# A change to a kernel

A Trainium2 kernel in Tile. Each change is traced through the code before it is run; then its result is given, and at the end why.

## The inputs

From the reference program:

~~~python
D_MODEL = 1024
BATCH = 1
SEQ = 1024
DEPTH = 1
RET_HEADS = 4
RET_HEAD_DIM = 128
RET_WIDTH = RET_HEADS * RET_HEAD_DIM
RET_CHUNK = 128
ROPE_BASE = 10000.0
SGU_GROUPS = 4
SGU_GROUP_DIM = 128
SGU_WIDTH = SGU_GROUPS * SGU_GROUP_DIM
SGU_CHUNK = 128
MIX_WIDTH = RET_WIDTH + SGU_WIDTH
PROJ_WIDTH = 4 * RET_WIDTH + 2 * SGU_WIDTH
D_FF = 2816
CONV_WIDTH = 3
EPS = 1e-6
kernel_name = "hymba_style_retention_sgu_convffn"
_first_inputs = setup_inputs
_narrow_inputs = setup_inputs
_drawn_inputs = setup_inputs
def setup_inputs(seed: int = 0) -> dict:
    key = jax.random.key(seed)
    ks = jax.random.split(key, 16)
    f32 = jnp.float32
    nrm = lambda k, shape, scale: jax.random.normal(k, shape, f32) * scale
    return {
        "x": nrm(ks[0], (BATCH, SEQ, D_MODEL), 1.0),
        "mix_norm_g": 1.0 + nrm(ks[1], (DEPTH, D_MODEL), 0.01),
        "w_in": nrm(ks[2], (DEPTH, D_MODEL, PROJ_WIDTH), D_MODEL ** -0.5),
        "ret_norm_g": 1.0 + nrm(ks[3], (DEPTH, RET_WIDTH), 0.01),
        "sgu_ln_g": 1.0 + nrm(ks[4], (DEPTH, SGU_GROUPS, SGU_GROUP_DIM), 0.01),
        "sgu_ln_b": nrm(ks[5], (DEPTH, SGU_GROUPS, SGU_GROUP_DIM), 0.01),
        "sgu_w_s": nrm(ks[6], (DEPTH, SGU_GROUPS, SGU_CHUNK, SGU_CHUNK), SGU_CHUNK ** -0.5),
        "sgu_b_s": 1.0 + nrm(ks[7], (DEPTH, SGU_GROUPS, SGU_CHUNK), 0.01),
        "w_out": nrm(ks[8], (DEPTH, MIX_WIDTH, D_MODEL), MIX_WIDTH ** -0.5),
        "ffn_norm_g": 1.0 + nrm(ks[9], (DEPTH, D_MODEL), 0.01),
        "w_up": nrm(ks[10], (DEPTH, D_MODEL, 2 * D_FF), D_MODEL ** -0.5),
        "conv_w": nrm(ks[11], (DEPTH, CONV_WIDTH, 2 * D_FF), CONV_WIDTH ** -0.5),
        "conv_b": nrm(ks[12], (DEPTH, 2 * D_FF), 0.01),
        "w_down": nrm(ks[13], (DEPTH, D_FF, D_MODEL), D_FF ** -0.5),
        "final_norm_g": 1.0 + nrm(ks[14], (D_MODEL,), 0.01),
    }
def setup_inputs(seed=0):
    import zlib
    import numpy as np
    out = dict(_first_inputs(seed))
    spreads = {}
    factors = {'mix_norm_g': 5.241,
     'ret_norm_g': 8.0,
     'sgu_ln_g': 8.0,
     'sgu_ln_b': 8.0,
     'sgu_b_s': 8.0,
     'ffn_norm_g': 8.0,
     'conv_b': 8.0,
     'final_norm_g': 5.738}
    for name, (base, spread) in spreads.items():
        noise = np.random.default_rng([zlib.crc32(name.encode()), seed]).standard_normal(out[name].shape)
        drawn = base * np.exp(spread * noise) if base else spread * noise
        out[name] = __import__('jax').numpy.asarray(drawn.astype(out[name].dtype))
    for name, factor in factors.items():
        out[name] = (out[name] * factor).astype(out[name].dtype)
    return out
def setup_inputs(seed=0):
    out = dict(_narrow_inputs(seed))
    wider = {'ret_norm_g': 8.2,
     'sgu_ln_g': 11.4,
     'sgu_ln_b': 10.43,
     'sgu_b_s': 8.06,
     'ffn_norm_g': 5.55,
     'conv_b': 5.52,
     'final_norm_g': 6.42}
    for name, times in wider.items():
        mean = out[name].mean()
        out[name] = (mean + times * (out[name] - mean)).astype(out[name].dtype)
    return out
def setup_inputs(seed=0):
    import zlib
    import numpy as np
    out = dict(_drawn_inputs(seed))
    spreads = {}
    factors = {}
    for name, (base, spread) in spreads.items():
        noise = np.random.default_rng([zlib.crc32(name.encode()), seed]).standard_normal(out[name].shape)
        drawn = base * np.exp(spread * noise) if base else spread * noise
        out[name] = __import__('jax').numpy.asarray(drawn.astype(out[name].dtype))
    for name, factor in factors.items():
        out[name] = (out[name] * factor).astype(out[name].dtype)
    return out
~~~

## The kernel

This version passes the check below. Parts that the changes do not touch are left out, as marked.

~~~python
import math
from contextlib import ExitStack
import numpy as np
import concourse.bass as bass
import concourse.tile as tile
from concourse import mybir
from concourse._compat import with_exitstack
F32 = mybir.dt.float32
F32R = mybir.dt.float32r
AF = mybir.ActivationFunctionType
ALU = mybir.AluOpType
P = 128
D = 1024
S = 1024
KT = D // P
NCH = S // P
NH = 4
NG = 4
FF = 2816
FT = FF // P
HALF = 512
EPS = 1e-6
PAIR = (P, 2, HALF)
KH = FT // 2
NB = 4 * KH
def host_constants():
    f = np.float32
    half = P // 2
    inv = np.power(10000.0, -np.arange(half) / half).astype(f)
    ang = (np.arange(S, dtype=f)[:, None] * inv[None, :]).astype(f)
    cos, sin = np.cos(ang).astype(f), np.sin(ang).astype(f)
    cosT = np.concatenate([cos.T, cos.T], 0)
    sinT = np.concatenate([sin.T, -sin.T], 0)
    lg = np.log(f(1.0) - np.power(f(2.0), f(-5.0) - np.arange(NH, dtype=f))).astype(f)
    pos = np.arange(P, dtype=f)
    diff = pos[None, :] - pos[:, None]
    scale = f(P ** -0.5)
    dm = np.where(diff[None] >= 0, np.exp(lg[:, None, None] * np.maximum(diff, f(0))[None]), f(0)).astype(f)
    maskT = (dm * scale).transpose(1, 0, 2)
    kdec = (np.exp(lg[:, None] * (f(P) - f(1) - pos)[None]).astype(f) * scale).T
    qdec = np.exp(lg[:, None] * (pos + f(1))[None]).astype(f)
    cdec = np.exp(lg * f(P)).astype(f)
    tri = (pos[:, None] <= pos[None, :]).astype(f)
    return {
        "mq": np.ascontiguousarray(np.stack([maskT, np.broadcast_to(qdec[None], (P, NH, P))], 2).astype(f)),
        "rope": np.ascontiguousarray(np.stack([cosT, sinT], 1).astype(f)),
        "kdec": np.ascontiguousarray(kdec.astype(f)),
# ... lines 48 to 51 left out
HC = host_constants()
VEC = {"g1": (0, 8), "g2": (8, 8), "gf": (16, 8), "gr": (24, 4), "lng": (28, 4), "kdec": (32, 4), "cw": (36, 132), "cb": (168, 44)}
NVEC = 212
@with_exitstack
def decoder_layer(ctx, tc, io, out):
    nc = tc.nc
    cp = ctx.enter_context(tc.tile_pool(name="cp", bufs=1))
    up = ctx.enter_context(tc.tile_pool(name="up", bufs=38))
    hp = ctx.enter_context(tc.tile_pool(name="hp", bufs=4))
    wp = ctx.enter_context(tc.tile_pool(name="wp", bufs=3))
    sp = ctx.enter_context(tc.tile_pool(name="sp", bufs=2))
    pp = ctx.enter_context(tc.tile_pool(name="pp", bufs=4, space=bass.MemoryType.PSUM))
    dp = ctx.enter_context(tc.tile_pool(name="dp", bufs=1, space=bass.MemoryType.DRAM))
    def U(name, dt=F32, shape=(P, 1024)):
        return up.tile(list(shape), dt, tag="u", name=name)
    def H(name, shape=(P, 512)):
        return hp.tile(list(shape), F32, tag="h", name=name)
    def A(name):
        return pp.tile([P, HALF], F32, tag="acc", name=name, bufs=5)
    def M(name, shape=(P, 512)):
        return pp.tile(list(shape), F32, tag="sm", name=name, bufs=3)
    def W(name):
        return wp.tile([P, 8, P], F32, tag="w", name=name, bufs=4)
    vec = cp.tile([P, NVEC], F32, name="vec")
    ident = cp.tile([P, P], F32, name="ident")
    ones = cp.tile([P, P], F32, name="ones")
    tri = cp.tile([P, P], F32, name="tri")
    epst = cp.tile([P, 1], F32, name="epst")
    mhalf = cp.tile([P, 8], F32, name="mhalf")
    rc1 = cp.tile([P, 8], F32, name="rc1")
    def V(key, j=None):
        o, n = VEC[key]
        return vec[:, o:o + n] if j is None else vec[:, o + j:o + j + 1]
    hs = lambda t, h: t[:, h * HALF:(h + 1) * HALF]
    cut = lambda n: slice(n * P, (n + 1) * P)
    def split_w(src, name, tile=None, eng=None):
        n = src.shape[1]
        if tile:
            wh, wl = tile(name + "h"), tile(name + "l")
        else:
            wh = wp.tile([P, 8, P], F32R, tag="wh", name=name + "h")
            wl = wp.tile([P, 8, P], F32R, tag="wl", name=name + "l")
        nc.scalar.activation(wh[:, :n], src, AF.Copy)
        (eng or nc.vector).tensor_tensor(wl[:, :n], src, wh[:, :n].bitcast(F32), ALU.subtract)
        return wh, wl
    def split_dma(src, name):
        h, l = [wp.tile([P, 8, P], F32R, tag=f"w{x}", name=name + x) for x in "hl"]
        nc.gpsimd.dma_start(h, src)
        nc.scalar.activation(l, h.bitcast(F32), AF.Copy, scale=-1.0)
        nc.gpsimd.dma_start(l, src, accum_op=ALU.add)
        return h, l
    def load_w(src, name, n=KT, tile=None):
        w = W(name)
        nc.sync.dma_start(w[:, :n], src)
        return split_w(w[:, :n], name, tile)
    def split(src, name):
        h, l = U(name + "h", F32R, src.shape), U(name + "l", F32R, src.shape)
        nc.scalar.activation(h, src, AF.Copy)
        nc.vector.tensor_tensor(l, src, h.bitcast(F32), ALU.subtract)
        return h, l
    def mm(ps, w, r):
        wh, wl = w
        n = len(r)
        for k in range(n):
            rh, rl = r[k]
            for t, (a, b) in enumerate(((wh, rh), (wh, rl), (wl, rh))):
                a = a[k] if isinstance(a, list) else a[:, k]
                nc.tensor.matmul(ps, a, b, start=(k == 0 and t == 0), stop=(k == n - 1 and t == 2))
    def product(ps, w, r, start, part=None):
        wh, wl = w
        n = len(r)
        todo = [(wh, k, b) for k in range(n) for b in r[k]] + [(wl, k, r[k][0]) for k in range(n)]
        for i, (a, k, b) in list(enumerate(todo))[part or slice(None)]:
            nc.tensor.matmul(ps, a[:, k], b, start=(start and i == 0), stop=(i == 3 * n - 1), skip_group_check=not start)
    def UW(name):
        return U(name, F32, (P, 8, P))
    class Unit:
        def __init__(u, ws, R, name, tile=W, kh=4):
            u.wa, u.wb = ws
            u.kh = kh
            u.a = [u.wa[:, o:o + kh] for o in (0, kh)] if not isinstance(u.wa, list) else u.wa
            u.R, u.name, u.tile = R, name, tile
        def sub(u, o, a, b, op=ALU.subtract, eng=None):
            (eng or nc.vector).tensor_tensor(o, a, b, op)
        def prep(u, src, key, eng=None):
            h, l = split_w(src, u.name + key, eng=eng)
            return [(h[:, o:o + u.kh], l[:, o:o + u.kh]) for o in range(0, src.shape[1], u.kh)]
        def prep_a(u, eng=None):
            u.La = u.prep(u.wa, "a", eng)
        def sums_s(u, eng=None):
            k = u.kh
            u.s = s = u.tile(u.name + "s")[:, :2 * k]
            u.sub(s[:, :k], u.wb[:, :k], u.wb[:, k:], ALU.add, eng)
            u.sub(s[:, k:], s[:, :k], u.a[0], eng=eng)
        def split_s(u):
            u.Ls = u.prep(u.s, "b")
        def prep_s(u):
            u.sums_s()
            u.split_s()
        def sums_t(u, eng=None):
            k = u.kh
            u.t = t = u.tile(u.name + "t")[:, :2 * k]
            u.sub(t[:, k:], u.s[:, k:], u.a[1], eng=eng)
            u.sub(t[:, :k], u.a[0], u.wb[:, :k], eng=eng)
        def split_t(u):
            u.Lt = u.prep(u.t, "c")
        def prep_t(u):
            u.sums_t()
            u.split_t()
        def prep_b(u):
            u.Lb = u.prep(u.wb[:, u.kh:], "d")[0]
        def m1(u, bank=A):
            u.X = bank(u.name + "X")
            product(u.X, u.La[0], u.R["R11"], True)
        def n1(u):
            u.s1 = H(u.name + "p1")
            nc.scalar.activation(u.s1, u.X, AF.Copy)
        def m2(u):
            u.Z = A(u.name + "Z")
            product(u.Z, u.La[1], u.R["R21"], True)
        def n2(u):
            u.ra = U(u.name + "ra")
            u.sub(hs(u.ra, 0), u.Z, u.s1, ALU.add)
        def m5(u):
            u.Y = A(u.name + "Y")
            product(u.Y, u.Ls[0], u.R["T1"], True)
        def n5(u):
            u.s5 = H(u.name + "p5")
            nc.scalar.activation(u.s5, u.Y, AF.Copy, scale=-1.0)
        def m6(u):
            product(u.X, u.Ls[1], u.R["T2"], False)
        def n6(u):
            u.s6 = H(u.name + "p6")
            nc.scalar.activation(u.s6, u.X, AF.Copy)
        def m3(u):
            product(u.Y, u.Lt[1], u.R["R22"], False)
        def n3(u):
            u.sub(hs(u.ra, 1), u.s6, u.Y)
        def m7(u):
            product(u.X, u.Lt[0], u.R["T3"], False)
        def n7(u):
            u.rb = U(u.name + "rb")
            u.sub(hs(u.rb, 1), u.X, u.s5, ALU.add)
        def m4(u):
            product(u.X, u.Lb, u.R["T4"], False)
        def n4(u):
            nc.scalar.activation(hs(u.rb, 0), u.X, AF.Copy)
        def p(u, i, *k):
            getattr(u, f"m{i}")(*k)
            getattr(u, f"n{i}")()
    def load_pair(srcs, name, tile=W):
        ws = [tile(f"{name}w{j}")[:, :src.shape[1]] for j, src in enumerate(srcs)]
        for w, src in zip(ws, srcs):
            nc.sync.dma_start(w, src)
        return ws
    def finish(u):
        u.prep_s()
        u.p(5)
        u.p(6)
        u.prep_t()
        u.p(3)
        u.p(7)
        u.prep_b()
        u.p(4)
        return u.ra, u.rb
    def unit(srcs, R, name):
        u = Unit(load_pair(srcs, name), R, name)
        if name[0] == "u":
            h, l = split_dma(srcs[0], name + "a")
            u.La = [(h[:, o:o + 4], l[:, o:o + 4]) for o in (0, 4)]
        else:
            u.prep_a()
        u.p(1)
        u.p(2)
        return finish(u)
    def block(R, key, parts):
        R[key] = []
        for j, p in enumerate(parts):
            h, l = split(p, f"{key}{j}")
            R[key] += [(h[:, m], l[:, m]) for m in range(p.shape[1])]
    def sub2(eng, o, a, b):
        for j in range(2):
            eng.tensor_tensor(o[j], a[j], b[j], ALU.subtract)
    def both(us, *names):
        for n in names:
            for u in us:
                u.p(n) if isinstance(n, int) else getattr(u, n)()
    wk = [H(f"wk0{j}", (P, 4, P)) for j in range(2)]
    wq, wsv = W("wq0"), W("wsv0")
    wv, wg = UW("wv0"), UW("wg0")
    raw = [[U(f"x{half}{j}", F32, PAIR) for j in range(4)] for half in range(2)]
    r11, r21, r12, r22 = raw[0][:2], raw[0][2:], raw[1][:2], raw[1][2:]
    nc.vector.memset(ones, 1.0)
    nc.vector.memset(epst, EPS)
    nc.vector.memset(mhalf, -0.5)
    with tc.manual_schedule(engines={mybir.EngineType.SP}):
        def ldx(half, j):
            nc.sync.dma_start(raw[half][j], io["xT"][:, 2 * j:2 * j + 2, half * HALF:(half + 1) * HALF])
        nc.sync.dma_start(vec, io["vec"])
        nc.sync.dma_start(wk[0], io["w_in"][:, 4, :4])
        ldx(0, 0)
        ldx(0, 1)
        nc.sync.dma_start(wk[1], io["w_in"][:, 4, 4:])
        nc.sync.dma_start(wv, io["w_in"][:, 8])
        ldx(0, 2)
        ldx(0, 3)
        nc.sync.dma_start(wsv, io["w_in"][:, 20])
        ldx(1, 0)
        ldx(1, 1)
        nc.sync.dma_start(wq, io["w_in"][:, 0])
        ldx(1, 2)
        ldx(1, 3)
        nc.sync.dma_start(wg, io["w_in"][:, 12])
    R = {k: [] for k in ("R11", "R21", "T1", "T2", "R22", "T3", "T4")}
    def hi_lo(key, t, j=None):
        h, l = [U(f"{key}{len(R[key])}{i}", F32R, PAIR) for i in "hl"]
        if j is None:
            nc.scalar.activation(h, t, AF.Copy)
            nc.vector.tensor_tensor(l, t, h.bitcast(F32), ALU.subtract)
        else:
            for m in range(2):
                nc.scalar.activation(h[:, m], t[:, m], AF.Identity, scale=V("g1", 2 * j + m))
            for m in range(2):
                nc.vector.scalar_tensor_tensor(l[:, m], t[:, m], V("g1", 2 * j + m), h[:, m].bitcast(F32), ALU.mult, ALU.subtract)
        R[key] += [(h[:, m], l[:, m]) for m in range(2)]
    def hi_lo_dma(key, t):
        h, l = [U(f"{key}{len(R[key])}{i}", F32R, PAIR) for i in "hl"]
        nc.scalar.activation(h, t, AF.Copy)
        nc.scalar.activation(l, h.bitcast(F32), AF.Copy, scale=-1.0)
        nc.gpsimd.dma_start(l, t, accum_op=ALU.add)
        R[key] += [(h[:, m], l[:, m]) for m in range(2)]
    def gain(t, j):
        for m in range(2):
            nc.scalar.activation(t[:, m], t[:, m], AF.Identity, scale=V("g1", 2 * j + m))
    def combine(o, x, j, y, op=ALU.subtract):
        for m in range(2):
            nc.vector.scalar_tensor_tensor(o[:, m], x[:, m], V("g1", 2 * j + m), y[:, m], ALU.mult, op)
    a0, b0 = us = [Unit([wk, wq], R, "A0"), Unit([wv, wg], R, "B0", UW)]
    g0 = Unit([wsv, None], R, "G0")
    def split_a(u, j):
        h, l = split_w(u.a[j], f"{u.name}a{j}")
        u.La += [(h, l)]
    xn = []
    ss1 = sp.tile([P, 8], F32, tag="ss", name="ss1")
    def load_xn(a, b):
        for n in range(a, b):
            xn.append(U(f"xn{n}"))
            nc.sync.dma_start(xn[n], io["xN"][:, n])
    def squares(a, b):
        for n in range(a, b):
            nc.scalar.activation(xn[n], xn[n], AF.Square, accum_out=ss1[:, n:n + 1])
    with tc.manual_schedule(engines={mybir.EngineType.PE, mybir.EngineType.DVE, mybir.EngineType.Activation}):
        a0.La = []
        split_a(a0, 0)
        hi_lo("R11", r11[0], 0)
        hi_lo("R11", r11[1], 1)
        a0.m1()
        split_a(a0, 1)
        b0.prep_a()
        b0.m1()
        hi_lo("R21", r21[0], 2)
        a0.n1()
        hi_lo("R21", r21[1], 3)
        a0.m2()
        g0.prep_a()
        b0.n1()
        b0.m2()
        gain(r12[0], 0)
        combine(r11[0], r11[0], 0, r12[0])
        a0.n2()
        gain(r12[1], 1)
        g0.m1(M)
        hi_lo("T1", r11[0])
        combine(r11[1], r11[1], 1, r12[1])
        gain(r22[0], 2)
        b0.n2()
        a0.sums_s()
        hi_lo("T1", r11[1])
        g0.n1()
        g0.m2()
        gain(r22[1], 3)
        a0.split_s()
        hi_lo_dma("R22", r22[0])
        a0.m5()
        b0.sums_s()
        g0.n2()
        load_xn(0, 3)
        b0.split_s()
        for j in range(2):
            nc.vector.tensor_tensor(r11[j], r22[j], r11[j], ALU.add)
        a0.n5()
        hi_lo_dma("R22", r22[1])
        b0.m5()
        for j in range(2):
            hi_lo("T2", r11[j])
        b0.n5()
        a0.m6()
        a0.sums_t()
        b0.m6()
        a0.split_t()
        b0.sums_t()
        b0.split_t()
        g0.wb = W("G0w1")
        nc.sync.dma_start(g0.wb, io["w_in"][:, 16])
        for j in range(2):
            nc.vector.tensor_tensor(r12[j], r22[j], r12[j], ALU.subtract)
        a0.n6()
        b0.n6()
        a0.m3()
        b0.m3()
        hi_lo("T3", r12[0])
        hi_lo("T3", r12[1])
        a0.n3()
        a0.m7()
        for j in range(2):
            combine(r21[j], r21[j], 2 + j, r11[j])
        dh, dl = [wp.tile([P, 8, P], F32R, tag=f"w{x}", name="d" + x) for x in "hl"]
        for j, i in enumerate((0, 12)):
            nc.gpsimd.dma_start(dh[:, 4 * j:4 * j + 4], io["w_in"][:, i, 4:])
        nc.scalar.activation(dl, dh.bitcast(F32), AF.Copy, scale=-1.0)
        for j, i in enumerate((0, 12)):
            nc.gpsimd.dma_start(dl[:, 4 * j:4 * j + 4], io["w_in"][:, i, 4:], accum_op=ALU.add)
        a0.Lb, b0.Lb = [(dh[:, o:o + 4], dl[:, o:o + 4]) for o in (0, 4)]
        b0.n3()
        hi_lo("T4", r21[0])
        b0.m7()
        a0.n7()
        hi_lo("T4", r21[1])
        a0.m4()
        b0.n7()
        g0.sums_s()
        squares(0, 1)
        g0.split_s()
        b0.m4()
        a0.n4()
        squares(1, 2)
        g0.sums_t()
        g0.m5()
        b0.n4()
        squares(2, 3)
        g0.m6()
        g0.n5()
        g0.split_t()
        g0.n6()
    load_xn(3, NCH)
    rope = [U("cosR"), U("sinR")]
    nc.sync.dma_start(ident, io["ident"])
    for j in range(2):
        nc.sync.dma_start(rope[j], io["rope"][:, j])
    nc.sync.dma_start(tri, io["tri"])
    early = [(u.ra, u.rb) for u in us]
    def rstd_columns(ss, width, name):
        n = ss.shape[1]
        ms = sp.tile([P, 8], F32, tag="ms", name=name + "ms")
        nc.vector.tensor_scalar(ms[:, :n], ss, 1.0 / width, EPS, ALU.mult, ALU.add)
        rc = sp.tile([P, 8], F32, tag="rc", name=name + "rc")
        nc.gpsimd.tensor_tensor(rc[:, :n], ms[:, :n], mhalf[:, :n], ALU.pow)
        return rc
    squares(3, NCH)
    nc.vector.tensor_copy(rc1, rstd_columns(ss1, D, "r1"))
    rb1 = U("rb1")
    dg = U("dg", F32, (P, 8, P))
    nc.vector.tensor_tensor(dg, ident.unsqueeze(1).to_broadcast([P, 8, P]), rc1.unsqueeze(2).to_broadcast([P, 8, P]), ALU.mult)
    for half in range(2):
        ps = M(f"r1bc{half}")
        nc.tensor.matmul(ps, ones, dg[:, half * 4:(half + 1) * 4], start=True, stop=True)
        nc.scalar.activation(hs(rb1, half), ps, AF.Copy)
    for j in range(2):
        nc.vector.tensor_tensor(rope[j], rope[j], rb1, ALU.mult)
    mixd = dp.tile([P, 8, S], F32, name="mixd")
    chunks = lambda t: t.rearrange("p (n c) -> p n c", c=P)
    def rotate(t, b):
        nc.vector.tensor_tensor(b[0:64], t[64:128], rope[1][64:128], ALU.mult)
        nc.vector.tensor_tensor(b[64:128], t[0:64], rope[1][0:64], ALU.mult)
        nc.vector.tensor_tensor(t, t, rope[0], ALU.mult)
        nc.gpsimd.tensor_tensor(t, t, b, ALU.add)
    def small4(name, f, n=4):
        ps = M(name, (P, 4, P))
        for j in range(n):
            f(ps[:, j], j)
        return ps
    def mixed(half):
        cols = slice(half * HALF, (half + 1) * HALF)
        rows = [(0, 2), (4, 6), (2, 3), (6, 7)]
        ld = [U(f"mr{half}{a}", F32, (P, b - a, HALF)) for a, b in rows]
        for t, (a, b) in zip(ld, rows):
            nc.sync.dma_start(t, mixd[:, a:b, cols])
        res = []
        for t, (a, b) in zip(ld, rows):
            hi, lo = split(t, f"mx{half}{a}")
            res += [(hi[:, m], lo[:, m]) for m in range(b - a)]
        return res
    MIX = [0, 1, 4, 5, 2, 6, 3, 7]
    for h in range(NH):
        hc = sp.tile([P, 4, P], F32, tag="hc", name=f"hc{h}")
        nc.sync.dma_start(hc[:, 0:2], io["mq"][:, h])
        kT, qT = early[0] if h == 0 else unit([io["w_in"][:, 4 + h], io["w_in"][:, h]], R, f"A{h}")
        kn, sT = U(f"kn{h}", F32, (P, 8, P)), U(f"sT{h}", F32, (P, 8, P))
        rotate(kT, kn.rearrange("p a b -> p (a b)"))
        rotate(qT, sT.rearrange("p a b -> p (a b)"))
        for half in range(2):
            pk = small4(f"pk{h}{half}", lambda o, j: nc.tensor.transpose(o, kT[:, cut(half * 4 + j)], ident))
            nc.scalar.activation(kn[:, half * 4:half * 4 + 4], pk, AF.Identity, scale=V("kdec", h))
        for half in range(2):
            ps = small4(f"pS{h}{half}", lambda o, j: nc.tensor.matmul(o, kT[:, cut(half * 4 + j)], qT[:, cut(half * 4 + j)], start=True, stop=True))
            nc.vector.tensor_tensor(sT[:, half * 4:half * 4 + 4], ps, hc[:, 0].unsqueeze(1).to_broadcast([P, 4, P]), ALU.mult)
        qd = chunks(qT)
        nc.gpsimd.tensor_tensor(qd, qd, hc[:, 1].unsqueeze(1).to_broadcast([P, 8, P]), ALU.mult)
        vT, sg = early[1] if h == 0 else unit([io["w_in"][:, 8 + h], io["w_in"][:, 12 + h]], R, f"B{h}")
        v = chunks(vT)
        pv = [small4(f"pv{h}{half}", lambda o, j: nc.tensor.transpose(o, vT[:, cut(half * 4 + j)], ident)) for half in range(2)]
        for half in range(2):
            nc.vector.tensor_tensor(v[:, half * 4:half * 4 + 4], pv[half], rc1[:, half * 4:half * 4 + 4].unsqueeze(2).to_broadcast([P, 4, P]), ALU.mult)
        nc.vector.tensor_tensor(sg, sg, rb1, ALU.mult)
        nc.scalar.activation(sg, sg, AF.Silu)
        pkv = [small4(f"pkv{h}{half}", lambda o, j: nc.tensor.matmul(o, kn[:, half * 4 + j], v[:, half * 4 + j], start=True, stop=True), 4 - half) for half in range(2)]
        st = kn
        for n in range(NCH - 1):
            src = pkv[n // 4][:, n % 4]
            if n == 0:
                nc.vector.tensor_copy(st[:, 0], src)
            else:
                nc.vector.scalar_tensor_tensor(st[:, n], st[:, n - 1], HC["cdec"][h], src, ALU.mult, ALU.add)
        ss = sp.tile([P, 8], F32, tag="ss", name=f"oss{h}")
        def attend(n):
            def f(o, j):
                nc.tensor.matmul(o, sT[:, n + j], v[:, n + j], start=True, stop=(n + j == 0))
                if n + j:
                    nc.tensor.matmul(o, qd[:, n + j], st[:, n + j - 1], start=False, stop=True)
            return f
        pos = [small4(f"po{h}{half}", attend(half * 4)) for half in range(2)]
        for half, po in enumerate(pos):
            lo = half * 4
            on = sT[:, lo:lo + 4]
            for j in range(4):
                nc.scalar.activation(on[:, j], po[:, j], AF.Square, accum_out=ss[:, lo + j:lo + j + 1])
            rc = rstd_columns(ss[:, lo:lo + 4], P, f"o{h}{half}")
            nc.vector.tensor_tensor(on, po, rc[:, :4].unsqueeze(2).to_broadcast([P, 4, P]), ALU.mult)
            pt = small4(f"pt{h}{half}", lambda o, j: nc.tensor.transpose(o, on[:, j], ident))
            nc.vector.scalar_tensor_tensor(hs(sg, half), pt.rearrange("p a b -> p (a b)"), V("gr", h), hs(sg, half), ALU.mult, ALU.mult)
        if h < NH - 1:
            nc.sync.dma_start(mixd[:, h], sg)
        g = h
        ws, cb = hc[:, 2], hc[:, 3]
        nc.sync.dma_start(ws, io["wsT"][:, g])
        nc.gpsimd.tensor_tensor(ws, ws, tri, ALU.mult)
        lb = sp.tile([P, P], F32, tag="lb", name=f"lb{g}", bufs=1)
        nc.sync.dma_start(lb, io["lnb"][g].partition_broadcast(P))
        nc.sync.dma_start(cb, io["bs"][g].partition_broadcast(P))
        pc = M(f"pc{g}", (P, P))
        nc.tensor.matmul(pc, lb, ws, start=True, stop=True)
        nc.vector.tensor_tensor(cb, pc, cb, ALU.add)
        if g:
            svT, u = unit([io["w_in"][:, 20 + g], io["w_in"][:, 16 + g]], R, f"G{g}")
        else:
            for i in (3, 7):
                g0.p(i)
            g0.prep_b()
            g0.p(4)
            svT, u = g0.ra, g0.rb
        if g == NG - 1:
            mx = [mixed(0), None]
            direct = [split(sg, "mx3")]
        nc.vector.tensor_tensor(u, u, rb1, ALU.mult)
        nc.scalar.activation(u, u, AF.Gelu)
        sv = chunks(svT)
        pt = [small4(f"psv{g}{half}", lambda o, j: nc.tensor.transpose(o, svT[:, cut(half * 4 + j)], ident)) for half in range(2)]
        bst = sp.tile([P, 8, 6], F32, tag="bst", name=f"bst{g}")
        mv = sp.tile([P, 8, 2], F32, tag="mv", name=f"mv{g}")
        for n in range(NCH):
            nc.scalar.activation(sv[:, n], pt[n // 4][:, n % 4], AF.Gelu, scale=rc1[:, n:n + 1])
        for n in range(NCH):
            nc.vector.bn_stats(bst[:, n], sv[:, n])
            nc.vector.bn_aggr(mv[:, n], bst[:, n])
        rv = rstd_columns(mv[:, :, 1], 1.0, f"v{g}")
        for n in range(NCH):
            nc.vector.tensor_scalar(sv[:, n], sv[:, n], mv[:, n, 0:1], rv[:, n:n + 1], ALU.subtract, ALU.mult)
        if g == NG - 1:
            mx[1] = mixed(1)
        pm = [small4(f"pmx{g}{half}", lambda o, j: nc.tensor.matmul(o, sv[:, half * 4 + j], ws, start=True, stop=True)) for half in range(2)]
        for half in range(2):
            m = sv[:, half * 4:half * 4 + 4]
            nc.vector.scalar_tensor_tensor(m, pm[half], V("lng", g), cb.unsqueeze(1).to_broadcast([P, 4, P]), ALU.mult, ALU.add)
            (nc.gpsimd if g < NG - 1 else nc.vector).tensor_tensor(hs(u, half), hs(svT, half), hs(u, half), ALU.mult)
        if g < NG - 1:
            nc.sync.dma_start(mixd[:, 4 + g], u)
    class Norm:
        def __init__(u, parts, name):
            u.parts, u.name, u.n = parts, name, parts[0].shape[1]
        def columns(u):
            nb = u.n // P
            pc = M(u.name + "pc", (P, nb * len(u.parts)))
            for i, t in enumerate(u.parts):
                for j in range(nb):
                    nc.tensor.matmul(pc[:, i * nb + j:i * nb + j + 1], t[:, cut(j)], ones[:, :1], start=True, stop=True)
            rc = sp.tile([P, 8], F32, tag="rc", name=u.name + "rc")
            if len(u.parts) > 1:
                nc.vector.reduce_sum(rc[:, :nb], pc.rearrange("p (a b) -> p b a", b=nb), axis=mybir.AxisListType.X)
                pc = rc[:, :nb]
            nc.scalar.activation(rc[:, :nb], pc, AF.Sqrt, scale=1.0 / D, bias=epst)
            nc.vector.reciprocal(rc[:, :nb], rc[:, :nb])
            u.dg = H(u.name + "dg")[:, :u.n].rearrange("p (a b) -> p a b", b=P)
            nc.vector.tensor_tensor(u.dg, ident.unsqueeze(1).to_broadcast([P, nb, P]), rc[:, :nb].unsqueeze(2).to_broadcast([P, nb, P]), ALU.mult)
        def spread(u):
            u.rs = M(u.name)[:, :u.n]
            nc.tensor.matmul(u.rs, ones, u.dg, start=True, stop=True)
            return u.rs
    x2d = dp.tile([P, 8, S], F32, name="x2d")
    direct.append(split(u, "mx7"))
    for half in range(2):
        mx[half] += [tuple(hs(t, half) for t in d) for d in direct]
    R = {}
# ... lines 564 to 566 left out
    KEEP = (0, 1, 4, 5, 6, 7)
    ORDER = [6, 7, 4, 5, 2, 3]
    Ur = lambda name: U(name, F32R, (P, 8, P))
    class Out:
        def __init__(u, th, n):
            u.th, u.n, u.cols = th, n, slice(th * HALF, (th + 1) * HALF)
            u.w = wo.pop(n) if n in wo else load_w(io["w_out"][:, n], f"wo{th}{n}", tile=Ur if th == 0 and n in KEEP[2:] else None)
            if th == 0 and n in KEEP:
                wo[n] = u.w
            if n % 2 == 0:
                t = U(f"xr{th}{n}", F32, PAIR)
                nc.sync.dma_start(t, io["xT"][:, n:n + 2, u.cols])
                xr[th][n // 2] = t
        def product(u):
            u.ps = A(f"po{u.th}{u.n}")
            mm(u.ps, [[t[:, k] for k in MIX] for t in u.w], mx[u.th])
        def residual(u):
            u.y = xr[u.th][u.n // 2][:, u.n % 2]
            nc.vector.tensor_tensor(u.y, u.ps, u.y, ALU.add)
            if u.n % 2:
                nc.sync.dma_start(x2d[:, u.n - 1:u.n + 1, u.cols], xr[u.th][u.n // 2])
        def square(u):
            u.sq = sqs[u.th] if u.n == 0 else H(f"xq{u.th}{u.n}")
            nc.scalar.activation(u.sq, u.y, AF.Square)
        def add(u):
            if u.n:
                nc.vector.tensor_tensor(sqs[u.th], sqs[u.th], u.sq, ALU.add)
        def all(u):
            for f in (u.product, u.residual, u.square, u.add):
                f()
    def prescaled(th):
        return [U(f"nx{th}{j}", F32, PAIR) for j in range(4)]
    def prescale(nx, th, n):
        nc.scalar.activation(nx[n // 2][:, n % 2], xr[th][n // 2][:, n % 2], AF.Identity, scale=V("g2", n))
    def scale(eng, t, rs):
        eng.tensor_tensor(t, t, rs.unsqueeze(1).to_broadcast(list(PAIR)), ALU.mult)
    for th, n in [(0, 0), (0, 1), (1, 0), (1, 1)]:
        Out(th, n).all()
# ... lines 605 to 607 left out
    for n in range(8):
        prescale(nx0, 0, n)
    with tc.manual_schedule(engines={mybir.EngineType.PE}):
        Out(1, ORDER[0]).all()
        nr = Norm([sqs[0]], "r20")
# ... lines 613 to 615 left out
    for t in nx0:
        scale(nc.vector, t, rs)
    r11, r21 = nx0[:2], nx0[2:]
    block(R, "R11", r11)
    block(R, "R21", r21)
    for n in ORDER[2:3]:
        Out(1, n).all()
# ... lines 623 to 632 left out
    for n in [0, 1] + ORDER[:-2]:
        prescale(nx1, 1, n)
    r12, r22 = nx1[:2], nx1[2:]
    o1, o2 = outs[-2:]
    def sub(o, a, b):
        nc.vector.tensor_tensor(o, a, b, ALU.subtract)
    def block_of(key, parts):
        R[key] = []
        for j, t in enumerate(parts):
            h, l = split(t, f"{key}{j}")
            R[key] += [(h[:, m], l[:, m]) for m in range(2)]
    with tc.manual_schedule(engines={mybir.EngineType.PE, mybir.EngineType.DVE, mybir.EngineType.Activation}):
        o1.product()
        o1.residual()
        o1.square()
        prescale(nx1, 1, o1.n)
        o1.add()
        u0.prep_s()
        o2.product()
        o2.residual()
        o2.square()
        prescale(nx1, 1, o2.n)
        u1.sums_s()
        u0.X = A("u0X")
        product(u0.X, u0.La[0], R["R11"], True)
        nr = Norm([sqs[1], o2.sq], "r21")
        nr.columns()
        u0.Z = A("u0Z")
        product(u0.Z, u0.La[1], R["R21"], True, slice(0, 6))
        rs = nr.spread()
        product(u0.Z, u0.La[1], R["R21"], True, slice(6, 12))
        u1.split_s()
        u0.n1()
        for j in range(2):
            scale(nc.vector, r12[j], rs)
            sub(r11[j], r11[j], r12[j])
        u0.n2()
        u1.p(1)
        block_of("T1", r11)
        u1.p(2)
        for j in range(2):
            scale(nc.vector, r22[j], rs)
            nc.vector.tensor_tensor(r11[j], r22[j], r11[j], ALU.add)
        u2.p(1, M)
# ... lines 677 to 699 left out
    BLK = {k: i for i, k in enumerate(("R11", "R21", "R22", "T1", "T3", "T4", "T2"))}
    gbs = [dp.tile([P, 7, n, HALF], F32, name=f"gb{n}") for n in (KH - 1, 1)]
    halves = lambda t: t.rearrange("p (a b) -> p a b", b=HALF)
    class Taps:
        def __init__(u, r, i):
            u.r, u.i = r, i
        def last(u):
            u.t = U(f"cv{u.i}")
            nc.scalar.activation(u.t, u.r, AF.Identity, scale=V("cw", 88 + u.i), bias=V("cb", u.i))
        def tap(u, d):
            nc.vector.scalar_tensor_tensor(u.t[:, d:], u.r[:, :S - d], V("cw", 88 - 44 * d + u.i), u.t[:, d:], ALU.mult, ALU.add)
        def all(u):
            u.last()
            u.tap(1)
            u.tap(2)
            return u.t
    def silu(t):
        nc.scalar.activation(t, t, AF.Silu)
    def gate(i, a, b, eng=None):
        (eng or nc.vector).tensor_tensor(a, a, b, ALU.mult)
        g[i] = halves(a)
    g = {}
    def conv(ra, rb, i):
        a = Taps(ra, i).all()
        silu(a)
        gate(i, a, Taps(rb, FT + i).all())
    def blocks_of(j):
        e, o = g.pop(2 * j), g.pop(2 * j + 1)
        gb, j = gbs[j // (KH - 1)], j % (KH - 1)
        nc.gpsimd.dma_start(gb[:, 0, j], e[:, 0])
        nc.gpsimd.dma_start(gb[:, 1:3, j], o)
        for x, y, z in ((e[:, 0], e[:, 1], e[:, 0]), (e[:, 1], o[:, 1], e[:, 1]), (o[:, 1], o[:, 1], e[:, 0]), (o[:, 0], o[:, 0], o[:, 1])):
            nc.gpsimd.tensor_tensor(x, y, z, ALU.subtract)
        nc.gpsimd.dma_start(gb[:, 3:5, j], e)
        nc.gpsimd.dma_start(gb[:, 5:7, j], o)
    class Up(Unit):
        def __init__(u, i):
            u.i = i
            super().__init__(load_pair([io["w_up"][:, j] for j in (i, FT + i)], f"u{i}"), R, f"u{i}")
            u.prep_a()
    KEY = {1: "R11", 2: "R21", 5: "T1", 6: "T2", 7: "T3", 4: "T4", 3: "R22"}
    SEQ = [2, 1, 5, 6, 3, 7, 4]
    wd = io["w_down"]
    a1, a2, b1, b2 = [wd[:, i, j] for i in range(2) for j in range(2)]
    SRC = {1: [a1], 2: [a2], 4: [b2], 5: [b1, b2], 6: [a1], 3: [a2], 7: [a1, b1]}
# ... lines 745 to 749 left out
        src = gbs[0][:, BLK[KEY[i]], 2 * j:2 * j + 2] if n == 2 else gbs[1][:, BLK[KEY[i]]]
# ... lines 751 to 760 left out
    def last_act(i, x):
        e = U(f"g{i}e", F32R, PAIR)
        nc.scalar.activation(e[:, 0], x, AF.Copy)
        nc.vector.tensor_tensor(e[:, 1], x, e[:, 0].bitcast(F32), ALU.subtract)
        act[i].append((e[:, 0], e[:, 1]))
# ... lines 766 to 774 left out
        for m, src in enumerate(SRC[i]):
# ... lines 776 to 790 left out
    def load_x2(n):
        x2[n] = U(f"x2{n}")
        nc.sync.dma_start(x2[n], x2d[:, n])
    def down(ps, i, p, start, ks, stop, cols=slice(0, HALF)):
        first = start
        todo = [(k, s) for k in ks for s in range(2)] + [(k, 2) for k in ks]
        for n, (k, s) in enumerate(todo):
            w, r = wts[i][p * KH + k], act[i][k]
            nc.tensor.matmul(ps, w[s // 2], r[s % 2][:, cols], start=first, stop=stop and n == len(todo) - 1, skip_group_check=True)
            first = False
    def acc(n, half, ps):
        o = hs(x2[n], half)
        nc.vector.tensor_tensor(o, ps, o, ALU.add)
    PREP = {2: [(load_act, j) for j in range(5)]}
# ... lines 805 to 808 left out
    def prep(i, n):
        for f, j in PREP[i][:n]:
            f(i, j)
        PREP[i] = PREP[i][n:]
    todo = [*early, finish(u2)]
    done = 0
    def conv_next():
        nonlocal done
        conv(*todo[done], done)
        if done % 2:
            blocks_of(done // 2)
        done += 1
# ... lines 821 to 827 left out
    manual.enter_context(tc.manual_schedule(engines={mybir.EngineType.PE}))
# ... lines 829 to 861 left out
    class Block:
        def __init__(u, b0, nb):
            u.blk, u.nb, u.key, u.n, u.t = slice(b0, b0 + nb), nb, b0, 0, None
        def square(u, n, add=True):
            u.t = H(f"x3q{u.key}{n}")[:, :u.nb] if u.n else sq[:, u.blk]
            nc.scalar.activation(u.t, x2[n][:, u.blk], AF.Square)
            if add and u.n:
                nc.vector.tensor_tensor(sq[:, u.blk], sq[:, u.blk], u.t, ALU.add)
            u.n += 1
        def norm(u, last=False):
            u.nr = Norm([sq[:, u.blk]] + [u.t] * last, f"r3{u.key}")
            u.nr.columns()
        def store(u, n):
            y = x2[n][:, u.blk]
            nc.vector.scalar_tensor_tensor(y, y, V("gf", n), u.nr.rs, ALU.mult, ALU.mult)
            nc.sync.dma_start(out[:, n, u.blk], y)
    ba, bb, bc = Block(HALF, HALF), Block(0, 256), Block(256, 256)
    X = [None] * 4
    Z = [M(f"dZ{p}") for p in range(3)] + [A("dZ3")]
# ... lines 881 to 908 left out
    with tc.manual_schedule(engines={mybir.EngineType.PE, mybir.EngineType.DVE, mybir.EngineType.Activation}):
        def squares(b, ns):
            return [lambda n=n: b.square(n) for n in ns]
        def stores(b, ns):
            return [lambda n=n: b.store(n) for n in ns]
# ... lines 914 to 929 left out
def kernel(**inputs):
# ... lines 931 to 934 left out
    def cols(w, kt):
        j = w.shape[1] // P
        return c(w.reshape(kt, P, j, P).transpose(1, 2, 0, 3))
    def per_part(v):
        return v.reshape(-1, P).T
# ... lines 940 to 958 left out
    io = {k: nc.dram_tensor(f"in_{k}", v.shape, F32, kind="ExternalInput").ap() for k, v in arrays.items()}
    out = nc.dram_tensor("out_0", (P, KT, S), F32, kind="ExternalOutput").ap()
# ... lines 961 to 966 left out
~~~

## The check

Each version is built for the chip and then run in the instruction-level simulator with its race detector on. The run must end, and the outputs must be finite and agree with the reference within bounds. A version can fail by a data race, a semaphore race, a deadlock, NaN or inf, wrong values, a read of memory that it has not written, or a refusal by the build. The simulator fills memory that was never written with NaN and refuses most reads of bytes that still belong to an earlier tile. Tile gives a tile its slot at its first write; tiles of one tag take their slots in the order in which the code first writes them, while other ready work may be reordered; a deadlock over slots is found when the kernel is built.

## Change 1, to the kernel above

~~~diff
--- before.py
+++ after.py
@@ -82,6 +82,7 @@
     def V(key, j=None):
         o, n = VEC[key]
         return vec[:, o:o + n] if j is None else vec[:, o + j:o + j + 1]
+    ng1 = cp.tile([P, 8], F32, name="ng1")
     hs = lambda t, h: t[:, h * HALF:(h + 1) * HALF]
     cut = lambda n: slice(n * P, (n + 1) * P)
     def split_w(src, name, tile=None, eng=None):
@@ -274,15 +275,19 @@
             for m in range(2):
                 nc.vector.scalar_tensor_tensor(l[:, m], t[:, m], V("g1", 2 * j + m), h[:, m].bitcast(F32), ALU.mult, ALU.subtract)
         R[key] += [(h[:, m], l[:, m]) for m in range(2)]
-    def hi_lo_dma(key, t):
+    def cast_dma(key, t):
         h, l = [U(f"{key}{len(R[key])}{i}", F32R, PAIR) for i in "hl"]
-        nc.scalar.activation(h, t, AF.Copy)
+        nc.gpsimd.dma_start(h, t)
+        R[key] += [(h[:, m], l[:, m]) for m in range(2)]
+        return h, l, t
+    def negated(h, l, *_):
         nc.scalar.activation(l, h.bitcast(F32), AF.Copy, scale=-1.0)
+    def add_dma(h, l, t):
         nc.gpsimd.dma_start(l, t, accum_op=ALU.add)
-        R[key] += [(h[:, m], l[:, m]) for m in range(2)]
-    def gain(t, j):
+    def gain(t, j, key="g1"):
+        g = (V("g1") if key == "g1" else ng1)[:, 2 * j:2 * j + 2]
         for m in range(2):
-            nc.scalar.activation(t[:, m], t[:, m], AF.Identity, scale=V("g1", 2 * j + m))
+            nc.scalar.activation(t[:, m], t[:, m], AF.Identity, scale=g[:, m:m + 1])
     def combine(o, x, j, y, op=ALU.subtract):
         for m in range(2):
             nc.vector.scalar_tensor_tensor(o[:, m], x[:, m], V("g1", 2 * j + m), y[:, m], ALU.mult, op)
@@ -300,7 +305,33 @@
     def squares(a, b):
         for n in range(a, b):
             nc.scalar.activation(xn[n], xn[n], AF.Square, accum_out=ss1[:, n:n + 1])
-    with tc.manual_schedule(engines={mybir.EngineType.PE, mybir.EngineType.DVE, mybir.EngineType.Activation}):
+    def part(u, key, i, src):
+        if key not in u.parts:
+            u.parts[key] = [wp.tile([P, 8, P], F32R, tag=f"w{x}", name=u.name + key + x) for x in "hl"]
+        o = slice(4 * i, 4 * i + 4)
+        h, l = [t[:, o] for t in u.parts[key]]
+        nc.scalar.activation(h, src[:, o], AF.Copy)
+        return lambda: nc.vector.tensor_tensor(l, src[:, o], h.bitcast(F32), ALU.subtract)
+    def halves_of(u, key):
+        h, l = u.parts[key]
+        return [(h[:, o:o + 4], l[:, o:o + 4]) for o in (0, 4)]
+    def s_part(u, i):
+        if not i:
+            u.s = u.tile(u.name + "s")
+            u.sub(u.s[:, :4], u.wb[:, :4], u.wb[:, 4:], ALU.add)
+        else:
+            u.sub(u.s[:, 4:], u.s[:, :4], u.a[0])
+        return part(u, "b", i, u.s)
+    def t_part(u, i):
+        if i:
+            u.t = u.tile(u.name + "t")
+            u.sub(u.t[:, 4:], u.s[:, 4:], u.a[1])
+        else:
+            u.sub(u.t[:, :4], u.a[0], u.wb[:, :4])
+        return part(u, "c", i, u.t)
+    for u in (a0, b0, g0):
+        u.parts = {}
+    with tc.manual_schedule(engines={mybir.EngineType.PE, mybir.EngineType.DVE, mybir.EngineType.Activation, mybir.EngineType.Pool}):
         a0.La = []
         split_a(a0, 0)
         hi_lo("R11", r11[0], 0)
@@ -310,61 +341,81 @@
         b0.prep_a()
         b0.m1()
         hi_lo("R21", r21[0], 2)
+        nc.vector.tensor_scalar(ng1, V("g1"), -1.0, None, ALU.mult)
         a0.n1()
         hi_lo("R21", r21[1], 3)
         a0.m2()
         g0.prep_a()
         b0.n1()
         b0.m2()
-        gain(r12[0], 0)
-        combine(r11[0], r11[0], 0, r12[0])
+        gain(r12[0], 0, "-")
+        combine(r11[0], r11[0], 0, r12[0], ALU.add)
         a0.n2()
-        gain(r12[1], 1)
+        gain(r12[1], 1, "-")
         g0.m1(M)
         hi_lo("T1", r11[0])
-        combine(r11[1], r11[1], 1, r12[1])
+        combine(r11[1], r11[1], 1, r12[1], ALU.add)
         gain(r22[0], 2)
         b0.n2()
-        a0.sums_s()
+        nc.gpsimd.dma_start(r12[0], r22[0], accum_op=ALU.add)
+        r22d = [cast_dma("R22", r22[0])]
+        f = s_part(a0, 0)
         hi_lo("T1", r11[1])
+        f()
         g0.n1()
         g0.m2()
+        f = s_part(b0, 0)
         gain(r22[1], 3)
-        a0.split_s()
-        hi_lo_dma("R22", r22[0])
+        f()
+        nc.gpsimd.dma_start(r12[1], r22[1], accum_op=ALU.add)
+        r22d.append(cast_dma("R22", r22[1]))
+        a0.Ls = halves_of(a0, "b")
+        b0.Ls = halves_of(b0, "b")
         a0.m5()
-        b0.sums_s()
+        b0.m5()
+        T2c = lambda j: nc.vector.tensor_tensor(r11[j], r22[j], r11[j], ALU.add)
+        T2c(0)
+        t = [[U(f"T2{j}{i}", F32R, PAIR) for i in "hl"] for j in range(2)]
+        T2h = lambda j: nc.scalar.activation(t[j][0], r11[j], AF.Copy)
+        T2l = lambda j: nc.vector.tensor_tensor(t[j][1], r11[j], t[j][0].bitcast(F32), ALU.subtract)
+        R["T2"] = [(h[:, m], l[:, m]) for h, l in t for m in range(2)]
+        T2h(0)
+        f = s_part(a0, 1)
+        a0.n5()
+        T2c(1)
+        T2h(1)
+        T2l(0)
+        T2l(1)
+        f()
+        a0.m6()
+        negated(*r22d[0])
+        negated(*r22d[1])
+        f = s_part(b0, 1)
+        h = t_part(a0, 1)
+        b0.n5()
+        f()
+        h()
+        b0.m6()
+        f = t_part(b0, 1)
+        for x in r22d:
+            add_dma(*x)
+        t3d = [cast_dma("T3", r12[j]) for j in range(2)]
+        f()
         g0.n2()
-        load_xn(0, 3)
-        b0.split_s()
-        for j in range(2):
-            nc.vector.tensor_tensor(r11[j], r22[j], r11[j], ALU.add)
-        a0.n5()
-        hi_lo_dma("R22", r22[1])
-        b0.m5()
-        for j in range(2):
-            hi_lo("T2", r11[j])
-        b0.n5()
-        a0.m6()
-        a0.sums_t()
-        b0.m6()
-        a0.split_t()
-        b0.sums_t()
-        b0.split_t()
-        g0.wb = W("G0w1")
-        nc.sync.dma_start(g0.wb, io["w_in"][:, 16])
-        for j in range(2):
-            nc.vector.tensor_tensor(r12[j], r22[j], r12[j], ALU.subtract)
         a0.n6()
+        for x in t3d:
+            negated(*x)
+        for x in t3d:
+            add_dma(*x)
+        a0.Lt = halves_of(a0, "c")
+        b0.Lt = halves_of(b0, "c")
+        f = t_part(a0, 0)
+        h = t_part(b0, 0)
+        f()
+        h()
         b0.n6()
         a0.m3()
         b0.m3()
-        hi_lo("T3", r12[0])
-        hi_lo("T3", r12[1])
-        a0.n3()
-        a0.m7()
-        for j in range(2):
-            combine(r21[j], r21[j], 2 + j, r11[j])
         dh, dl = [wp.tile([P, 8, P], F32R, tag=f"w{x}", name="d" + x) for x in "hl"]
         for j, i in enumerate((0, 12)):
             nc.gpsimd.dma_start(dh[:, 4 * j:4 * j + 4], io["w_in"][:, i, 4:])
@@ -372,28 +423,49 @@
         for j, i in enumerate((0, 12)):
             nc.gpsimd.dma_start(dl[:, 4 * j:4 * j + 4], io["w_in"][:, i, 4:], accum_op=ALU.add)
         a0.Lb, b0.Lb = [(dh[:, o:o + 4], dl[:, o:o + 4]) for o in (0, 4)]
+        g0.wb = W("G0w1")
+        nc.sync.dma_start(g0.wb, io["w_in"][:, 16])
+        combine(r21[0], r21[0], 2, r11[0])
+        hi_lo("T4", r21[0])
+        a0.n3()
+        combine(r21[1], r21[1], 3, r11[1])
         b0.n3()
-        hi_lo("T4", r21[0])
+        hi_lo("T4", r21[1])
+        a0.m7()
         b0.m7()
         a0.n7()
-        hi_lo("T4", r21[1])
+        f = s_part(g0, 0)
         a0.m4()
+        h = s_part(g0, 1)
+        f()
+        h()
         b0.n7()
-        g0.sums_s()
-        squares(0, 1)
-        g0.split_s()
+        load_xn(0, 4)
+        f = t_part(g0, 1)
         b0.m4()
+        f()
+        f = t_part(g0, 0)
+        f()
+        squares(0, 2)
         a0.n4()
-        squares(1, 2)
-        g0.sums_t()
+        g0.Ls, g0.Lt = halves_of(g0, "b"), halves_of(g0, "c")
         g0.m5()
+        squares(2, 3)
+        load_xn(4, NCH)
         b0.n4()
-        squares(2, 3)
         g0.m6()
         g0.n5()
-        g0.split_t()
+        squares(3, 4)
+        g0.prep_b()
         g0.n6()
-    load_xn(3, NCH)
+        g0.m3()
+        squares(4, 6)
+        g0.n3()
+        g0.m7()
+        squares(6, NCH)
+        g0.n7()
+        g0.m4()
+        g0.n4()
     rope = [U("cosR"), U("sinR")]
     nc.sync.dma_start(ident, io["ident"])
     for j in range(2):
@@ -407,7 +479,6 @@
         rc = sp.tile([P, 8], F32, tag="rc", name=name + "rc")
         nc.gpsimd.tensor_tensor(rc[:, :n], ms[:, :n], mhalf[:, :n], ALU.pow)
         return rc
-    squares(3, NCH)
     nc.vector.tensor_copy(rc1, rstd_columns(ss1, D, "r1"))
     rb1 = U("rb1")
     dg = U("dg", F32, (P, 8, P))
@@ -504,10 +575,6 @@
         if g:
             svT, u = unit([io["w_in"][:, 20 + g], io["w_in"][:, 16 + g]], R, f"G{g}")
         else:
-            for i in (3, 7):
-                g0.p(i)
-            g0.prep_b()
-            g0.p(4)
             svT, u = g0.ra, g0.rb
         if g == NG - 1:
             mx = [mixed(0), None]
~~~

### Trace

1. The hunks in order.
 - `ng1`: a new [P, 8] F32 tile in pool `cp`.
 - `hi_lo_dma` becomes `cast_dma`, `negated` and `add_dma`. They use tag `u` tiles with F32R dtype and gpsimd DMAs.
 - `gain` gets a key that selects `vec` or `ng1`.
 - `part`, `halves_of`, `s_part` and `t_part` are new. They split tags `wh`/`wl` by halves of four blocks, and Pool joins the manual schedule.
 - The schedule body: r12 is negated, `combine` uses add, T3 is formed by an accumulating DMA, T2 is staged, and G0's m3, m7, m4 and the remaining squares move into it.
 - The later `squares(3, NCH)` goes, and head 0's G0 steps (p(3), p(7), prep_b, p(4)) go from the head loop.

2. The algebra. Before, `combine` gave r11 = g·r11 − g·r12 and T3 was r22 − g·r12. Now r12 holds −g·r12, `combine(..., ALU.add)` gives the same r11, and `nc.gpsimd.dma_start(r12[0], r22[0], accum_op=ALU.add)` gives r22 − g·r12. T2 = r22 + r11 and T4 = g·r21 − r11 keep their order through `T2c` and `combine(r21[0], r21[0], 2, r11[0])`. The values agree.

3. Is `ng1` written before it is read? `nc.vector.tensor_scalar(ng1, V("g1"), -1.0, None, ALU.mult)` stands before `gain(r12[0], 0, "-")`. For j = 1 the slice is columns 2:4, as `V("g1", 2 * j + m)` had. The bytes are ready.

4. The new DMAs. Cast and accumulate must come from gpsimd, and the Trainium skill's DMA page ties both to SWDGE; all of them are issued there. That page also says two DMAs on one queue are not ordered. The accumulate into r12 and the cast that reads r12 touch the same tile, and Tile tracks that dependency and puts in the semaphore. `negated` writes l before `add_dma` accumulates into it. No unordered pair appears.

5. Tags `wh`/`wl`, three buffers. First writes run: A0a0, A0a1, B0a, G0a, A0b, B0b, A0c, B0c, d, G0b, G0c, G0d. The fourth needs a0.m1, A0b needs a0.m2, B0b needs b0.m2, A0c needs g0.m2, B0c needs a0.m6, d needs b0.m6, G0b needs a0.m7, G0c needs b0.m7 and G0d needs b0.m4. Each of those stands earlier in PE order. `halves_of` is called after both halves' tile exists, and half 1 of A0b is written by `s_part(a0, 1)` before `a0.m6()`. This tag holds.

6. Tag `h`, four buffers: wk00, wk01, A0p1, B0p1. G0p1 takes A0p1's slot and A0p5 takes B0p1's. B0p5 comes before `g0.n2()`, so can it get a slot? `h = t_part(a0, 1)` does the last read of wk01 just before `b0.n5()`, so that slot is free. A0p6 takes G0p1's after `g0.n2()`, and B0p6 takes wk00's after `t_part(a0, 0)`. This one also closes.

7. PSUM tag `acc`, five banks: A0X, B0X, A0Z, B0Z, G0Z. A0Y waits for a0.n2 and B0Y for b0.n2, both earlier on DVE. G0Y comes after g0.n2. `g0.n7()` reads X before `g0.m4()` accumulates into it. No bank is short.

8. Tag `u`, `bufs=38`, inside the schedule. wv, wg and eight raw tiles make 10; R11 and R21 bring 18; A0ra, T1, B0ra, the two R22 h tiles and B0s bring 27; T2 brings 31; R22's l tiles 33; B0t 34; T3's h tiles 36; G0ra 37; T3's first l tile 38. The second T3 l tile is the 39th. The r22 tiles have their last read in `add_dma` over `r22d`, issued before the T3 casts, so two slots come back. At the end of T4 and n7 the held tiles are 28 of R plus A0ra, A0rb, B0ra, B0rb and G0ra, that is 33. Five are free: xn0 to xn3 take four, and `squares(0, 2)` and `squares(2, 3)` return three before `load_xn(4, NCH)` needs four. The block completes, and `g0.n7()` then writes G0rb.

9. Tag `u` after the schedule. Now held: 28 tiles of R (seven keys, two j, h and l; every `unit` of heads 1 to 3 reads all of them), A0ra, A0rb, B0ra, B0rb, G0ra and the new G0rb. That is 34. `cosR`, `sinR` and `rb1` bring 37, and all three are read again in later heads. `dg` is the 38th and returns after the two `r1bc` matmuls.

10. Head 0. `kn, sT = U(f"kn{h}", ...), U(f"sT{h}", ...)`. `rotate(kT, kn...)` writes kn first, giving 38. `rotate(qT, sT...)` makes the first write of sT, the 39th. In the version before, G0rb was first written at `g0.p(7)` in the later part of head 0, so the count here was 33 + 3 + 2 = 38, exactly full. The removed removal point matters: one more tile is now alive, and `bufs=38` is unchanged.

11. Can any of the 38 be released without sT?
 - kT (A0ra): its last read is the `pS` matmul, whose other operand is qT after rotation. `rotate` multiplies qT's halves into sT before `nc.vector.tensor_tensor(t, t, rope[0], ALU.mult)` and the add, so it needs sT.
 - qT: read by `pS` and then kept as `qd` for `attend`.
 - kn: kept as `st` for `attend`.
 - vT and sg: vT is read in `pkv` and `attend`, sg until its `mixd` store after the head's norm.
 - R and rope: needed by heads 1 to 3; rb1 as well.

12. Could G0's own chain run ahead, since other ready work may be reordered, and release G0ra or G0rb? The chain begins with `small4(f"psv{g}{half}", ...)`, a tag `sm` tile. Tiles of that tag are first written in code order, and `pS00` comes before `psv00`. `pS00` needs the rotated qT, hence sT. So svT (G0ra) cannot be transposed, its last read in `hs(svT, half)` cannot come, and u (G0rb) is not stored to `mixd`. The same order blocks `pkv`. sT waits for a slot, and every slot's release waits for sT.

13. Remaining places: name `part` is shadowed only as `product`'s parameter, the lambdas bind locals of `part`, and removing `squares(3, NCH)` is covered by `squares(3, 4)`, `squares(4, 6)` and `squares(6, NCH)`. The left-out lines inside the head loop are none, so the count in steps 9 to 12 rests on printed code.

14. Weighing: values, ordering and the other tags hold. The `u` pool needs 39 live tiles at head 0's second `rotate` with 38 slots, on any schedule. The forecast is a slot deadlock that the build should find.

Verdict before the run: it deadlocks (chance of passing: 5 in 100).

### Result

The version deadlocked.

~~~text
DeadlockException: Deadlock detected!
Tile lb1_1195 (needed by I-1196, InstDMACopy from kernel.py::570) is waiting for a slot of tag 'lb' of pool 'sp' (bufs=1); all of that tag's slots are held by lb0_756.
Tile hc2_1391 (needed by I-1392, InstDMACopy from kernel.py::518) is waiting for a slot of tag 'hc' of pool 'sp' (bufs=2); all of that tag's slots are held by hc0_638, hc1_827.
Tile sT0_641 (needed by I-646, InstTensorTensor from kernel.py::495) is waiting for a slot of tag 'u' of pool 'up' (bufs=38); all of that tag's slots are held by A0ra_222, A0rb_469, B0ra_247, B0rb_492, G0ra_382, G0rb_599, R110h_125, R110l_126, R112h_131, R112l_132, R210h_171, R210l_172, R212h_180, R212l_181, R220h_250, R220l_251, R222h_287, R222l_288, T10h_239, T10l_240, T12h_258, T12l_259, T20h_317, T20l_318, T21h_319, T21l_320, T30h_375, T30l_376, T32h_378, T32l_379, T40h_433, T40l_434, T42h_441, T42l_442, cosR_615, kn0_640, rb1_626, sinR_616.
Tile B1Y_1034 (needed by I-1035, InstMatmult from kernel.py::126) is waiting for a slot of tag 'acc' of pool 'pp' (bufs=5); all of that tag's slots are held by A1X_837, A1Y_874, A1Z_852, B1X_997, B1Z_1012.
Tile B1dh_1097 (needed by I-1099, InstActivation from kernel.py::95) is waiting for a slot of tag 'wh' of pool 'wp' (bufs=3); all of that tag's slots are held by A1dh_937, B1bh_1030, B1ch_1066.
Tile G1t_1275 (needed by I-1277, InstTensorTensor from kernel.py::136) is waiting for a slot of tag 'w' of pool 'wp' (bufs=4); all of that tag's slots are held by B1w1_990, G1s_1239, G1w0_1201, G1w1_1202.
If the tiles on a line above must be live at the same time, raise bufs= for their tag or give some of them another tag.
  line 1028, in kernel: with tile.TileContext(nc, schedule_with_timeline_sim=True) as tc:
~~~

## Trying a fix

Step 10 found it: the message's `sT0_641` is the 39th tile of tag `u`, and `G0rb_599`, first written by the moved `g0.n7()`, fills one of 38 slots. A repair must hold G0rb elsewhere; tag `w`, idle through head 0, keeps the moved chain whole.

~~~diff
--- before.py
+++ after.py
@@ -192,5 +192,5 @@
             product(u.X, u.Lt[0], u.R["T3"], False)
         def n7(u):
-            u.rb = U(u.name + "rb")
+            u.rb = W("G0rb").rearrange("p a b -> p (a b)") if u.name == "G0" else U(u.name + "rb")
             u.sub(hs(u.rb, 1), u.X, u.s5, ALU.add)
         def m4(u):
~~~

At `sT0` tag `u` then holds 33 + 3 + 2 = 38 tiles. In tag `w`, wsv0, G0w1, G0s and G0t have their last reads before `g0.n7()`, so G0rb gets a slot and no SBUF is added. Until its `mixd` store, A1 has three `w` slots and A1t may wait, but head 0 needs nothing from A1. The remaining risk is a value or race fault that the deadlock hid. Chance of passing: 77 in 100.

The patched version passed the check.

The run confirms that the deadlock is cured with the moved G0 chain kept; the patched version was not run on a chip. The cause's "idle through head 0" is too wide: head 0's own code leaves tag `w` alone, but head-1 units load ahead into it. Holding G0rb there until its `mixd` store gives up one slot of that run-ahead, and A1t waits. "A repair must hold G0rb elsewhere" is too strict: one holder fewer in tag `u` at `sT0` is what the count asks for, so another holder kept elsewhere, or `G0rb` first written at its old place, would meet it too.

## Why change 1 failed

The rule is the check's: a tile takes its slot at its first write, and tiles of one tag are first written in code order. A slot therefore comes back only if the last uses of some holder do not depend on the tile that waits. Before the change, `g0.p(7)` in the head loop protected these lines: it stood after head 0's attention, where `G0rb` could take a returned slot.

On a chip. The build stops while the instructions are being ordered, so no program exists and nothing reaches a chip.

The trace in hindsight. The forecast of the deadlock was right, and steps 9 to 12 decided it; steps 10 to 12 hold. Step 9 has two tiles in the wrong order: `dg` is first written before `rb1`, so `dg` is the 37th tile and `rb1` the 38th; the 37 that remain once `dg` returns are the same. The count of the version before in step 10, 28 + 5 + 3 + 2 = 38, recounts. The result settles the doubt in step 12 whether G0's chain could run ahead and free a slot: both `G0ra` and `G0rb` stand among the holders. The patched version's pass bears out step 14 that values, ordering and the other tags hold.

To carry over. When a change moves a tile's first write earlier, recount its tag's live tiles at every later first write up to the old place, and ask of each holder whether its last read needs the waiting tile or a tag order behind it. A tag that was exactly full, here 38 of 38, has room for one longer life only where some holder can return its slot without the tile that waits.
